# A change to a kernel

A Trainium2 kernel in Tile. Each change is traced through the code before it is run; then its result is given, and at the end why.

## The inputs

From the reference program:

~~~python
D_MODEL = 1024
BATCH = 1
SEQ = 512
DEPTH = 2
GRID_W = 64
CTX_LEN = 256
D_MIX = D_MODEL
D_FF = 2816
N_MOD = 9
EPS = 1e-6
GLA_H = 4
GLA_DK = 32
GLA_DV = 64
GLA_LORA = 16
GLA_TAU = 16.0
GLA_CHUNK = 64
SSM_H = 4
SSM_P = 64
SSM_G = 2
SSM_N = 64
SSM_CONV = 3
SSM_CHUNK = 64
SSM_DI = SSM_H * SSM_P
SSM_CONV_CH = SSM_DI + 2 * SSM_G * SSM_N
RWKV_H = 4
RWKV_N = 64
RWKV_D = RWKV_H * RWKV_N
RWKV_W_LORA = 64
RWKV_A_LORA = 64
RWKV_G_LORA = 128
RWKV_GN_EPS = 64e-5
ATT_HQ = 4
ATT_HKV = 2
ATT_GROUP = ATT_HQ // ATT_HKV
ATT_HD = 64
ATT_BLOCK = 128
ROPE_THETA = 10000.0
ROPE_AXIS_DIM = ATT_HD // 2
GLA_COLS = [GLA_H * GLA_DK, GLA_H * GLA_DK, GLA_H * GLA_DV, GLA_H * GLA_DV, GLA_LORA]
SSM_COLS = [SSM_DI, SSM_CONV_CH, SSM_H]
RWKV_COLS = [RWKV_D, RWKV_D, RWKV_D, RWKV_W_LORA, RWKV_A_LORA, RWKV_G_LORA]
ATT_COLS = [ATT_HQ * ATT_HD, ATT_HKV * ATT_HD, ATT_HKV * ATT_HD]
GROUP_COLS = [sum(GLA_COLS), sum(SSM_COLS), sum(RWKV_COLS), sum(ATT_COLS)]
~~~

The reference program's inputs, by name, type and shape:

~~~text
x: float32 [1, 512, 1024]
c: float32 [1, 1024]
ctx: float32 [1, 256, 1024]
c_ctx: float32 [1024]
norm_g: float32 [2, 3, 1024]
w_mod: float32 [2, 1024, 9216]
b_mod: float32 [2, 9216]
ffn_in: float32 [2, 2, 1024, 5632]
ffn_out: float32 [2, 2, 2816, 1024]
w_in: float32 [2, 1024, 3092]
w_out: float32 [2, 1024, 1024]
gla_w_dec: float32 [2, 2, 16, 128]
gla_b_dec: float32 [2, 2, 128]
gla_norm: float32 [2, 64]
ssm_conv_w: float32 [2, 3, 512]
ssm_conv_b: float32 [2, 512]
ssm_dt_bias: float32 [2, 2, 4]
ssm_a_log: float32 [2, 2, 4]
ssm_d: float32 [2, 4]
ssm_norm: float32 [2, 256]
rwkv_shift_mu: float32 [2, 2, 1024]
rwkv_w0: float32 [2, 2, 256]
rwkv_w_dec: float32 [2, 2, 64, 256]
rwkv_a0: float32 [2, 256]
rwkv_w_a: float32 [2, 64, 256]
rwkv_w_g: float32 [2, 128, 256]
rwkv_k_k: float32 [2, 256]
rwkv_k_a: float32 [2, 256]
rwkv_r_k: float32 [2, 4, 64]
rwkv_ln_g: float32 [2, 256]
rwkv_ln_b: float32 [2, 256]
att_q_norm: float32 [2, 64]
att_k_norm: float32 [2, 64]
~~~

## The kernel

This version passes the check below. Parts that the changes do not touch are left out, as marked.

~~~python
import math
from contextlib import ExitStack
import concourse.bass as bass
import concourse.tile as tile
from concourse import mybir
F32 = mybir.dt.float32
F32R = mybir.dt.float32r
BF16 = mybir.dt.bfloat16
I32 = mybir.dt.int32
AF = mybir.ActivationFunctionType
ALU = mybir.AluOpType
AX = mybir.AxisListType
PSUM = bass.MemoryType.PSUM
DRAM = bass.MemoryType.DRAM
L = 2
D = 1024
KD = 8
NX = 512
NC = 256
NT = 768
# ... lines 21 to 26 left out
for _n, _w in (("ng", 24), ("bm", 72), ("gb", 2), ("gn", 1), ("cw", 12), ("cb", 4), ("sd", 2), ("sn", 2),
               ("mu", 16), ("w0", 4), ("a0", 2), ("kk", 2), ("ka", 2), ("rk", 2), ("lg", 2), ("lb", 2),
# ... lines 29 to 31 left out
NV = _o
# ... lines 33 to 42 left out
class Net:
    def __init__(self, ctx, tc, A, out):
        self.ctx, self.tc, self.nc, self.A, self.out = ctx, tc, tc.nc, A, out
    def load(self, dst, src, eng=None):
        (eng or self.nc.sync).dma_start(out=dst, in_=src)
    def mm(self, out, lhsT, rhs, start=True, stop=True, skip=False):
        self.nc.tensor.matmul(out, lhsT=lhsT, rhs=rhs, start=start, stop=stop, skip_group_check=skip)
    def mm3(self, out, whi, wlo, hhi, hlo, first, last, n):
        segs = [(0, NX)] + ([(NX, NT)] if n == NT else [])
        prods = [(whi, hhi), (whi, hlo), (wlo, hhi)]
        for i, (w, h) in enumerate(prods):
            for a, b in segs:
                self.mm(out[:, a:b], w, h[:, a:b], start=first and i == 0, stop=last and i == 2)
    def split(self, hi, lo, src):
        self.nc.scalar.activation(out=hi, in_=src, func=AF.Copy)
        self.nc.vector.tensor_tensor(lo, src, hi.bitcast(F32), op=ALU.subtract)
# ... lines 59 to 61 left out
    def v(self, l, name, i=0, w=1):
        o = VEC[name] + i
        return self.vec[l][:, o:o + w]
    def rsqrt(self, pool, val, n, cap=None, tag=""):
# ... lines 66 to 69 left out
        nc.vector.tensor_scalar(t.bitcast(I32), val.bitcast(I32), 1, None, op0=ALU.logical_shift_right)
        nc.vector.tensor_scalar(r.bitcast(I32), t.bitcast(I32), -1, 0x5F3759DF, op0=ALU.mult, op1=ALU.add)
        nc.vector.tensor_scalar(hv, val, -0.5, None, op0=ALU.mult)
        for _ in range(3):
            nc.vector.tensor_tensor(t, r, hv, op=ALU.mult)
            nc.vector.tensor_tensor(t, t, r, op=ALU.mult)
            nc.vector.scalar_tensor_tensor(out=r, in0=t, scalar=1.5, in1=r, op0=ALU.add, op1=ALU.mult)
        if cap is not None:
            nc.vector.tensor_scalar(r, r, cap, None, op0=ALU.min)
        return r
    def consts(self):
        ctx, tc, nc, A = self.ctx, self.tc, self.nc, self.A
        cp = ctx.enter_context(tc.tile_pool(name="cp", bufs=1))
        self.cst = cp.tile([128, NCST], F32, name="cst")
        self.vec = [cp.tile([128, NV], F32, name=f"vec{l}") for l in range(L)]
        self.mod = [cp.tile([128, 2, 72], F32, name=f"mod{l}") for l in range(L)]
        self.gs = [cp.tile([128, 2, 24], F32, name=f"gs{l}") for l in range(L)]
        self.hg = [cp.tile([128, 2, 24], F32, name=f"hg{l}") for l in range(L)]
        self.hp = ctx.enter_context(tc.tile_pool(name="hp", bufs=1))
        self.dp = ctx.enter_context(tc.tile_pool(name="dp", bufs=1, space=DRAM))
        self.xd = self.dp.tile([KD, 128, NT], F32, name="xd")
        self.ident = self.c("id", 128)
    def new_h(self):
        hi = [self.hp.tile([128, NT], F32R, tag=f"hh{k}", name=f"hh{k}") for k in range(KD)]
        lo = [self.hp.tile([128, NT], F32R, tag=f"hl{k}", name=f"hl{k}") for k in range(KD)]
        return hi, lo
    def open_dense(self):
        st = ExitStack()
        tc = self.tc
        p = lambda **k: st.enter_context(tc.tile_pool(reuse_waits="tile", **k))
# ... lines 100 to 112 stand in the diff
        hi = pool.tile([128, nk, w], F32R, tag="whi", name="whi")
        lo = pool.tile([128, nk, w], F32R, tag="wlo", name="wlo")
# ... lines 115 to 121 stand in the diff
        nc.scalar.activation(out=self.cb, in_=self.cb, func=AF.Silu)
    def mod_tile(self, l, j):
        nc = self.nc
        w = self.mp.tile([128, D], F32, tag="wm", name="wm")
        self.load(w, self.A["w_mod"][l, j])
        for s in range(2):
# ... lines 128 to 235 stand in the diff
            for j in range(8 * i, 8 * i + 8):
                calls.append(lambda j=j: self.mod_tile(l, j))
            calls.append(lambda i=i: self.mod_done(l, i))
        return calls
    def spill_x(self, nt):
        for k in range(KD):
            self.load(self.xd[k, :, :nt], self.X[k][:, :nt])
    def reload_x(self, nt):
        for k in range(KD):
            self.load(self.X[k][:, :nt], self.xd[k, :, :nt])
    def open_mix(self):
        st = ExitStack()
        self.rp = st.enter_context(self.tc.tile_pool(name="rp", bufs=1, reuse_waits="tile"))
        self.turn = 0
        return st
    def open_first(self):
        st = ExitStack()
        p = lambda **k: st.enter_context(self.tc.tile_pool(reuse_waits="tile", **k))
        self.gx = p(name="gs", bufs=1)
        self.gw = p(name="gw", bufs=2)
        self.wq = p(name="wq", bufs=3)
        self.sp = p(name="s1", bufs=1)
        self.pj = p(name="pk", bufs=2, space=PSUM)
        self.pm = p(name="pn", bufs=2, space=PSUM)
        self.rbank = "pg"
        return st
    def open_second(self):
# ... lines 263 to 265 left out
        self.sp = p(name="s2", bufs=1)
        self.pm = p(name="pr", bufs=4, space=PSUM)
        self.pj = p(name="pa", bufs=1, space=PSUM)
# ... lines 269 to 276 left out
    def y_tile(self, y, k):
        y[k] = self.hp.tile([128, NT], F32, tag=f"hl{k}", name=f"y{k}")
        return y[k]
    BANKS = {"pg": 2, "ps": 2, "pr": 3, "pc": 2, "po": 1}
    def bank(self, tag=None):
        tag = tag or self.rbank
        return self.pm.tile([128, 512], F32, tag=tag, name=tag, bufs=self.BANKS[tag])
    def proj(self, l, name, h, n=NT):
        ti = TILES.index(name)
        hi, lo = h
        pt = self.pj.tile([128, 1024], F32, tag="pj", name="pj")
        for q in range(2):
            sl = slice(4 * q, 4 * q + 4)
            whi, wlo = self.weights(self.A["w_in"][l, ti, :, sl], 4, 128, self.wq)
            for kk in range(4):
                k = 4 * q + kk
                self.mm3(pt, whi[:, kk], wlo[:, kk], hi[k], lo[k], k == 0, k == KD - 1, n)
        return pt
    def copy(self, dst, src, eng=0):
        if eng:
            self.nc.vector.tensor_copy(dst, src)
        else:
            self.nc.scalar.activation(out=dst, in_=src, func=AF.Copy)
    def scan(self, out, src, d):
        if d:
            out, src = out[:, ::-1], src[:, ::-1]
        self.nc.vector.tensor_tensor_scan(out, self.c("rst", NT), src, 0.0, ALU.mult, ALU.add)
    def group_stats(self, sqs, sel, n, nt, tag):
        ps = self.bank(tag)
        m = n * len(sqs)
        for t in range(nt // 128):
            for i, sq in enumerate(sqs):
                self.mm(ps[:, t * m + i * n:t * m + i * n + n], sq[:, 128 * t:128 * t + 128], sel)
        return ps[:, :nt // 128 * m]
    def spread(self, r, m, i, n, nt, w, tag):
        nc = self.nc
        nb = nt // 128
        w = w.rearrange("p (t a b) -> p t a b", a=n, b=128 // n)[:, :nb]
        rv = r.rearrange("p (t m) -> p t m", m=m)[:, :, i * n:i * n + n]
        nc.scalar.activation(out=w, in_=rv.unsqueeze(3).to_broadcast([128, nb, n, 128 // n]), func=AF.Copy)
        step = 3 if nb == 6 else nb
        for t0 in range(0, nb, step):
# ... lines 319 to 322 left out
            yield slice(128 * t0, 128 * (t0 + step)), ps[:, :128 * step]
    def segs(self, nt):
        return ((0, NX), (NX, NT))[:1 if nt == NX else 2]
    def tokmajor(self, dst, src, tag, eng=0):
        for t0 in (0, 3):
            ps = self.bank(tag)
            for t in range(3):
                self.nc.tensor.transpose(ps[:, 128 * t:128 * t + 128], src[:, 128 * (t0 + t):128 * (t0 + t) + 128],
# ... lines 331 to 334 left out
    def x_gla_in(self, l, h, nt, U):
        for name, n in (("misc", NT), ("gk", NT), ("gq", nt)):
            pt = self.proj(l, name, h, n)
            t = dict(gq=U[0], gk=U[1], misc=U[2])[name]
            rows = slice(0, 32) if name == "misc" else slice(0, 128)
            self.copy(t[rows, :n], pt[rows, :n])
        self.vT = []
        for i in range(2):
            pt = self.proj(l, f"gv{i}", h)
            t = self.gw.tile([128, NT], F32, tag="w", name="gv", bufs=3)
            self.copy(t, pt[:, :NT])
            self.vT.append(self.gt(f"vT{i}", (6, 128)))
            self.tokmajor(self.vT[i], t, "pg", i)
    def x_gla_dir(self, l, d, U, nt):
# ... lines 349 to 351 left out
        bias = self.v(l, "gb", d)
        e, ls = w("e"), w("ls")
        for a, b in self.segs(NT):
            zp = self.bank("pg")
            self.mm(zp[:, :b - a], self.sw[0:16, 768 + 128 * d:896 + 128 * d], misc[0:16, a:b])
            nc.scalar.activation(out=e[:, a:b], in_=zp[:, :b - a], func=AF.Abs, bias=bias)
            nc.vector.tensor_scalar(ls[:, a:b], zp[:, :b - a], bias, 0.0, op0=ALU.add, op1=ALU.min)
        nc.scalar.activation(out=e, in_=e, func=AF.Exp, scale=-1.0)
        nc.scalar.activation(out=e, in_=e, func=AF.Ln, bias=self.c("one", 1))
# ... lines 361 to 363 left out
        nc.scalar.activation(out=P, in_=ls, func=AF.Exp, scale=1.0 / 16)
        nc.scalar.activation(out=ls, in_=ls, func=AF.Exp, scale=-1.0 / 16)
# ... lines 366 to 372 left out
        nc.gpsimd.tensor_tensor(kd.rearrange("p (c t) -> p c t", t=64), kn.rearrange("p (c t) -> p c t", t=64),
                                dec.unsqueeze(2).to_broadcast([128, 12, 64]), op=ALU.mult)
# ... lines 375 to 378 left out
        for t in range(6):
            for e in range(2):
                es = slice(64 * e, 64 * e + 64)
                for hh in range(4):
                    self.mm(pss[e][32 * hh:32 * hh + 32, 64 * t:64 * t + 64], kt[es, t, 32 * hh:32 * hh + 32],
# ... lines 384 to 386 left out
        for n, nx in zip(order, order[1:]):
# ... lines 388 to 393 left out
    def x_gla_block(self, l, b, D, yg):
        nc, gw = self.nc, self.gw
        mask = self.c("mgb", 256).rearrange("p (d t) -> p d t", d=2).unsqueeze(1).to_broadcast([128, 2, 2, 128])
        am = []
        for hh in range(4):
            hs = slice(32 * hh, 32 * hh + 32)
            pa = self.bank("pg")
            for tt in range(2):
                t = 2 * b + tt
                ts = slice(128 * t, 128 * t + 128)
                for d in range(2):
                    self.mm(pa[:, 256 * tt + 128 * d:256 * tt + 128 * d + 128], D[d][1][hs, ts], D[d][0][hs, ts])
# ... lines 406 to 409 left out
            am.append(a2)
        for hp in range(2):
            py = self.bank("pg")
            for tt in range(2):
                for e in range(2):
                    hh = 2 * hp + e
                    self.mm(py[64 * e:64 * e + 64, 128 * tt:128 * tt + 128],
                            self.vT[hp][:, 2 * b + tt, 64 * e:64 * e + 64], am[hh][:, tt])
            for c in range(4):
                n = 4 * b + c
                for e in range(2):
                    hs = slice(64 * hp + 32 * e, 64 * hp + 32 * e + 32)
                    for d in range(2):
                        self.mm(py[64 * e:64 * e + 64, 256 + 64 * c:320 + 64 * c], D[d][2][hs, n],
                                D[d][0][hs, 64 * n:64 * n + 64], d == 0, d == 1, skip=True)
# ... lines 425 to 427 left out
    def gate(self, l, name, h, nt, tag):
        nc = self.nc
        pt = self.proj(l, name, h, nt)
        g = self.gt(tag)
        nc.scalar.activation(out=g[:, :nt], in_=pt[:, :nt], func=AF.Tanh, scale=0.5)
        nc.vector.scalar_tensor_tensor(out=g[:, :nt], in0=g[:, :nt], scalar=1.0, in1=pt[:, :nt],
                                       op0=ALU.add, op1=ALU.mult)
        return g
    def x_gla_end(self, l, yg, g, y, nt):
        nc = self.nc
        nb = nt // 128
        sqs = []
        for i in range(2):
            sq = self.gt(f"cb{i}")
            nc.scalar.activation(out=sq[:, :nt], in_=yg[i][:, :nt], func=AF.Square)
            sqs.append(sq)
        st = self.group_stats(sqs, self.c("hs", 2), 2, nt, "pg")
        val = self.sp.tile([128, 24], F32, tag="val24_g", name="val")
        nc.vector.tensor_scalar(val[:, :4 * nb], st, 1.0 / 64, EPS, op0=ALU.mult, op1=ALU.add)
        rs = self.rsqrt(self.sp, val[:, :4 * nb], 4 * nb, tag="g")
        gh = self.gt("gh", (1,))
        nc.vector.tensor_scalar(gh, self.v(l, "gn"), 0.5, None, op0=ALU.mult)
        for i in range(2):
            w = self.gw.tile([128, NT], F32, tag="w", name="spr", bufs=3)
            for sl, ps in self.spread(rs, 4, i, 2, nt, w, "pg"):
                nc.vector.scalar_tensor_tensor(out=yg[i][:, sl], in0=yg[i][:, sl], scalar=gh, in1=ps,
                                               op0=ALU.mult, op1=ALU.mult)
            nc.gpsimd.tensor_tensor(self.y_tile(y, i)[:, :nt], g[i][:, :nt], yg[i][:, :nt], op=ALU.mult)
    def x_ssm_in(self, l, h, nt):
        nc = self.nc
        F = []
        for i, name in enumerate(("xs0", "xs1", "sB", "sC")):
            n = nt if name == "sC" else NT
            u = self.proj(l, name, h, n)
            cv = self.gw.tile([128, NT], F32, tag="ws", name="cv")
            nc.scalar.activation(out=cv[:, :n], in_=u[:, :n], func=AF.Identity, scale=self.v(l, "cw", 4 + i),
                                 bias=self.v(l, "cb", i))
            for a, b in self.segs(n):
# ... lines 466 to 470 left out
            nc.scalar.activation(out=f[:, :n], in_=cv[:, :n], func=AF.Tanh, scale=0.5)
            nc.vector.scalar_tensor_tensor(out=f[:, :n], in0=f[:, :n], scalar=1.0, in1=cv[:, :n],
                                           op0=ALU.add, op1=ALU.mult)
            F.append(f)
        return F
    def x_ssm(self, l, F, misc, need_ctx):
        nc, gw = self.nc, self.gw
        nt = NT if need_ctx else NX
# ... lines 479 to 486 left out
        for t in range(6):
            self.mm(pd[:, 32 * t:32 * t + 32], misc[0:32, 128 * t:128 * t + 128], self.ident[0:32, 0:32])
# ... lines 489 to 493 left out
        for d in range(2):
            nc.vector.tensor_tensor(dt[:, d], pdv, db[:, d].unsqueeze(1).to_broadcast([128, 6, 4]), op=ALU.add)
        nc.scalar.activation(out=u, in_=dt, func=AF.Abs)
        nc.scalar.activation(out=u, in_=u, func=AF.Exp, scale=-1.0)
# ... lines 498 to 510 left out
        nc.vector.tensor_tensor(u, dt, ea.unsqueeze(2).to_broadcast([128, 2, 6, 4]), op=ALU.mult)
# ... lines 512 to 525 left out
        for b in blocks:
            for g in range(2):
                gs = slice(64 * g, 64 * g + 64)
# ... lines 529 to 538 left out
        for g in range(2):
            W = self.gt("sW", (6, 2, 64))
            for d in range(2):
                last = 0 if d else 63
                sg = self.gt("sg", (6, 2, 64))
# ... lines 544 to 582 left out
        for d in range(2):
# ... lines 584 to 617 left out
            for b in blocks:
                bs = slice(256 * b, 256 * b + 256)
                for g in range(2):
                    gs = slice(64 * g, 64 * g + 64)
# ... lines 622 to 627 left out
    def x_ssm_end(self, l, F, z, y, nt):
        nc = self.nc
        nb = nt // 128
# ... lines 631 to 637 left out
                th = self.gw.tile([128, NT], F32, tag="ws", name="th")
# ... lines 639 to 641 left out
        val = self.sp.tile([128, 6], F32, tag="val6_s", name="val")
        nc.vector.tensor_scalar(val[:, :nb], st, 1.0 / 256, EPS, op0=ALU.mult, op1=ALU.add)
        rs = self.rsqrt(self.sp, val[:, :nb], nb, tag="s")
        w = self.gw.tile([128, NT], F32, tag="ws", name="spr")
        for g in range(2):
            self.y_tile(y, 2 + g)
        for sl, ps in self.spread(rs, 1, 0, 1, nt, w, "ps"):
# ... lines 649 to 654 left out
        ps = self.proj(l, name, h, n)
# ... lines 656 to 663 left out
    def sigmoid_from(self, out, src, bias=None):
# ... lines 665 to 667 left out
    def x_rwkv_consts(self, l):
# ... lines 669 to 673 left out
        self.half = self.rp.tile([128, 6], F32, tag="half", name="half")
        nc.vector.tensor_scalar(self.half, self.v(l, "w0", 0, 6), 0.5, None, op0=ALU.mult)
        self.sw = self.rp.tile([128, 1024], F32, tag="sw", name="sw")
# ... lines 677 to 684 left out
    def x_rwkv_prep(self, l, hp, r, k, v):
        nc = self.nc
        a = self.room(f"qd{hp}")
        for sl, ps in self.lora(slice(64, 128), slice(128 * hp, 128 * hp + 128), self.wa):
            nc.scalar.activation(out=a[:, sl], in_=ps, func=AF.Tanh, scale=0.5, bias=self.half[:, 4 + hp:5 + hp])
        nc.vector.tensor_scalar(a, a, 0.5, 0.5, op0=ALU.mult, op1=ALU.add)
        sq = self.t3()
        nc.scalar.activation(out=sq, in_=k, func=AF.Square, scale=self.v(l, "kk", hp))
        st = self.group_stats([sq], self.c("hs", 2), 2, NT, None)
        val = self.sp.tile([128, 12], F32, tag="val_r", name="val")
        nc.vector.tensor_scalar(val, st, 1e-30, None, op0=ALU.max)
        rs = self.rsqrt(self.sp, val, 12, 1e12, tag="r")
        kk = self.room(f"kn{hp}")
        for sl, ps in self.spread(rs, 2, 0, 2, NT, self.t3(), None):
            nc.vector.scalar_tensor_tensor(out=kk[:, sl], in0=k[:, sl], scalar=self.v(l, "kk", hp), in1=ps,
                                           op0=ALU.mult, op1=ALU.mult)
# ... lines 701 to 703 left out
        nc.gpsimd.tensor_tensor(a, a, kk, op=ALU.mult)
        return r, k, v, kk, a
    def x_rwkv_decay(self, l, hp, d):
        nc = self.nc
        ls = self.t3()
        for sl, ps in self.lora(slice(0, 64), slice(256 * d + 128 * hp, 256 * d + 128 * hp + 128), self.wa):
            nc.scalar.activation(out=ls[:, sl], in_=ps, func=AF.Tanh, scale=0.5,
                                 bias=self.half[:, 2 * d + hp:2 * d + hp + 1])
# ... lines 712 to 719 left out
    def decayed(self, d, b, kk, P, out):
# ... lines 721 to 724 left out
        i0, i1, e = (slice(1, 64), slice(0, 63), 0) if d == 0 else (slice(0, 63), slice(1, 64), 63)
# ... lines 726 to 728 left out
    def x_rwkv_n(self, hp, d, b, U, dec, nd):
        nc, gw = self.nc, self.gw
        kk, bb = U[3:]
# ... lines 732 to 738 left out
        A = gw.tile([128, 2, 4, 64], F32, tag="wb", name="ns")
        for hh in range(2):
# ... lines 741 to 748 left out
    def x_rwkv_unit(self, l, hp, d, b, U, dec, want):
        nc, rw = self.nc, self.rw
        r, k, v, kk, bb = U
# ... lines 752 to 775 left out
        for hh in range(2):
# ... lines 777 to 784 left out
        pt = self.bank()
# ... lines 786 to 790 left out
        pt = self.bank()
# ... lines 792 to 795 left out
        for c in range(4):
            for hh in range(2):
                u = 64 * (2 * c + hh)
                self.mm(pa[64:128, u:u + 64], A0[0:64, hh, c], ZV[0:64, c, hh])
        self.copy(ZV[64:128], pa[64:128].rearrange("p (c h t) -> p c h t", c=4, h=2))
        return A0, A1, ZV, ZU, R2
    def x_rwkv_inverse(self, d, nd, td, pd):
        nc = self.nc
        N = self.room("gS0", (32, 32), 96)
        X = self.room("gS1", (32, 32), 96)
        self.load(N.rearrange("p s t -> p (s t)"), nd.rearrange("b p h c s t -> (b p h c) (s t)"))
        nc.gpsimd.memset(X, 0.0)
        nc.gpsimd.memset(X.rearrange("p s t -> p (s t)")[:, ::33], 1.0)
        for s in (range(31) if d == 0 else range(31, 0, -1)):
            tt, jj = (slice(s + 1, 32), slice(0, s + 1)) if d == 0 else (slice(0, s), slice(s, 32))
            nt, nj = tt.stop - tt.start, jj.stop - jj.start
            T = self.rp.tile([96, 256], F32, tag="T", name="T")
            tv = T[:, :nt * nj].rearrange("p (a b) -> p a b", a=nt)
            nc.vector.tensor_tensor(tv, N[:, s, tt].unsqueeze(2).to_broadcast([96, nt, nj]),
                                    X[:, s, jj].unsqueeze(1).to_broadcast([96, nt, nj]), op=ALU.mult)
            nc.vector.tensor_tensor(X[:, tt, jj], X[:, tt, jj], tv, op=ALU.add)
        self.load(pd.rearrange("p h c s t -> (p h c) (s t)"), X.rearrange("p s t -> p (s t)")[48 * d:48 * d + 48])
        nc.scalar.activation(out=N, in_=X.rearrange("p t s -> p s t"), func=AF.Copy)
        self.load(td.rearrange("b p h c s t -> (b p h c) (s t)"), N.rearrange("p s t -> p (s t)"))
    def x_rwkv_solve(self, hp, d, b, unit, td, pd):
        nc, rw = self.nc, self.rw
        A0, A1, ZV, ZU, R2 = unit
        cs = slice(4 * b, 4 * b + 4)
        r1 = slice(64 + 32 * d, 96 + 32 * d)
        r2 = slice(96 - 32 * d, 128 - 32 * d)
        c2 = slice(32 - 32 * d, 64 - 32 * d)
        P1 = rw.tile([128, 2, 4, 32], F32, tag="P1", name="P1")
        for hh in range(2):
            self.load(P1[r1, hh], pd[hp, hh, cs].rearrange("c s t -> s c t"))
        for i in range(2):
            rows = slice(64 + 32 * i, 96 + 32 * i)
            for hh in range(2):
                self.load(A0[rows, hh, :, 32 * i:32 * i + 32], td[i, hp, hh, cs].rearrange("c s t -> s c t"))
        py = self.bank()
        for c in range(4):
            for hh in range(2):
                u = 32 * (2 * c + hh)
                self.mm(py[r2, u:u + 32], A0[r1, hh, c, c2], P1[r1, hh, c])
# ... lines 839 to 841 left out
        for c in range(4):
            for hh in range(2):
                u = 32 * (2 * c + hh)
                self.mm(px[r1, u:u + 32], YT[r2, u:u + 32], A0[r2, hh, c, c2])
# ... lines 846 to 848 left out
        for c in range(4):
            for hh in range(2):
                self.mm(pw[64 * hh:64 * hh + 64, 64 * c:64 * c + 64], ZU[64:128, c, hh], A0[64:128, hh, c])
# ... lines 852 to 854 left out
        for c in range(4):
            for hh in range(2):
                u = 64 * (2 * c + hh)
                self.mm(pu[64:128, u:u + 64], A0[64:128, hh, c], ZV[64:128, c, hh])
        self.copy(ZU[64:128], pu[64:128].rearrange("p (c h t) -> p c h t", c=4, h=2))
        return WT
    def x_rwkv_step(self, d, n, unit, WT, PC, H, Hn, ya, want):
# ... lines 862 to 865 left out
        hsl = [slice(0, 64), slice(64, 128)]
        if H is not None:
            self.mm(pc[64:128, 0:128], WT[:, c], H.rearrange("p h x -> p (h x)"))
# ... lines 869 to 872 left out
        for hh, hs in enumerate(hsl):
            self.mm(pc[hs, 128:192], A1[:, hh, c, 1], ZV[:, c, hh])
        if want:
            if H is not None:
                self.mm(pc[:, 192:256], H.rearrange("p h x -> p (h x)"), R2[:, c], True, False, skip=True)
            for hh, hs in enumerate(hsl):
                self.mm(pc[hs, 192:256], ZV[:, c, hh], A1[:, hh, c, 0], H is None, True, skip=True)
        for hh, hs in enumerate(hsl):
# ... lines 881 to 892 left out
    def rwkv_inverses(self, l, U):
        T = []
        for d in range(2):
# ... lines 896 to 898 left out
            T.append((td, pd))
# ... lines 900 to 905 left out
    def rwkv(self, l, U, T, ya, need_ctx):
        order = ((2, 0, 1), (2, 1, 0))
        for d in range(2):
            want = lambda b: need_ctx or b != 2
            units, PC, WT = {}, [], {}
            for hp in range(2):
                dec = self.x_rwkv_decay(l, hp, d)
                PC.append(dec[2])
# ... lines 914 to 922 left out
            for i, n in enumerate(self.chunks(d)):
# ... lines 924 to 926 left out
    def x_rwkv_end(self, l, hp, U, ya, nt):
        nc = self.nc
        nb = nt // 128
        r, k, v, kk, bb = U
        for a, b in self.segs(nt):
            mu = self.bank()
            self.mm(mu[:, :b - a], self.c("bones", 128), ya[:, a:b])
            nc.vector.scalar_tensor_tensor(out=ya[:, a:b], in0=mu[:, :b - a], scalar=-1.0 / 64, in1=ya[:, a:b],
                                           op0=ALU.mult, op1=ALU.add)
        sq = self.t3()
        nc.scalar.activation(out=sq[:, :nt], in_=ya[:, :nt], func=AF.Square)
        st = self.group_stats([sq], self.c("hs", 2), 2, nt, None)
        val = self.sp.tile([128, 12], F32, tag="val_r", name="val")
        nc.vector.tensor_scalar(val[:, :2 * nb], st, 1.0 / 64, 64e-5, op0=ALU.mult, op1=ALU.add)
        rs = self.rsqrt(self.sp, val[:, :2 * nb], 2 * nb, tag="r")
        for sl, ps in self.spread(rs, 2, 0, 2, nt, self.t3(), None):
            nc.vector.scalar_tensor_tensor(out=ya[:, sl], in0=ya[:, sl], scalar=self.v(l, "lg", hp), in1=ps,
                                           op0=ALU.mult, op1=ALU.mult)
        for a, b in self.segs(nt):
            bo = self.bank()
            self.mm(bo[:, :b - a], self.c("bones", 128), r[:, a:b])
# ... lines 948 to 951 left out
            self.mm(g[:, :b - a], self.sw[:, 512 + 128 * hp:640 + 128 * hp], self.sg[:, a:b])
            nc.vector.tensor_tensor(ya[:, a:b], ya[:, a:b], g[:, :b - a], op=ALU.mult)
    def x_att_in(self, l, name, h, n):
        pt = self.proj(l, name, h, n)
        st = self.gw.tile([128, NT], F32, tag="ws", name="stage")
        self.copy(st[:, :n], pt[:, :n])
        d = self.dp.tile([128, NT], F32, tag=f"u{l}{name}", name=f"u{l}{name}")
        self.load(d[:, :n], st[:, :n])
        self.ud[name] = d
    def x_att(self, l, y, need_ctx):
        nc = self.nc
        aw = lambda i, n: self.hp.tile([128, NT], F32, tag=f"hh{i}", name=n)
        rope = [aw(1 + i, "rope")[:, :NX] for i in range(2)]
        for i in range(2):
            self.load(rope[i], self.A["rope"][:, i])
        T = []
        for i, name in enumerate(("ak", "qA", "qB")):
            nt = NT if need_ctx or i == 0 else NX
            nb = nt // 128
            f = self.hp.tile([128, NT], F32, tag=f"hh{4 + i}", name="f")
            self.load(f[:, :nt], self.ud[name][:, :nt])
            sq = aw(0, "sq")
            nc.scalar.activation(out=sq[:, :nt], in_=f[:, :nt], func=AF.Square)
            st = self.group_stats([sq], self.c("hs", 2), 2, nt, "po")
            val = self.sp.tile([128, 12], F32, tag="val_a", name="val")
            nc.vector.tensor_scalar(val[:, :2 * nb], st, 1.0 / 64, EPS, op0=ALU.mult, op1=ALU.add)
            rs = self.rsqrt(self.sp, val[:, :2 * nb], 2 * nb, tag="a")
            w = aw(0, "spr")
            for sl, ps in self.spread(rs, 2, 0, 2, nt, w, "po"):
                nc.vector.scalar_tensor_tensor(out=f[:, sl], in0=f[:, sl], scalar=self.v(l, "qn" if i else "kn"),
                                               in1=ps, op0=ALU.mult, op1=ALU.mult)
            sw = aw(3, "swp")
            nc.vector.stream_shuffle(sw[:, :NX], f[:, :NX], [(j + 16) % 32 for j in range(32)])
            nc.gpsimd.tensor_tensor(sw[:, :NX], sw[:, :NX], rope[1], op=ALU.mult)
            nc.gpsimd.tensor_tensor(f[:, :NX], f[:, :NX], rope[0], op=ALU.mult)
            nc.gpsimd.tensor_tensor(f[:, :NX], f[:, :NX], sw[:, :NX], op=ALU.add)
            T.append(f)
        k, q = T[0], T[1:]
        vf = aw(0, "vf")
        self.load(vf, self.ud["av"])
# ... lines 992 to 995 left out
        for t in range(6 if need_ctx else 4):
            keys = [(0, NX), (NX, NT)] if t < 4 else [(NX, NT)]
            k0 = keys[0][0]
            ot = self.rw.tile([128, 4, 64], F32, tag="ot", name="ot")
            for hh in range(4):
                g = hh // 2
                gs = slice(64 * g, 64 * g + 64)
                qq = q[hh % 2]
                ps = self.pj.tile([128, 1024], F32, tag="sc", name="sc")
                for a, b in keys:
                    self.mm(ps[:, a:b], qq[gs, 128 * t:128 * t + 128], k[gs, a:b])
                mx = self.sp.tile([128, 1], F32, tag="mx_a", name="mx", bufs=2)
                nc.vector.tensor_reduce(mx, ps[:, k0:NT], axis=AX.X, op=ALU.max)
                nc.vector.tensor_scalar(mx, mx, -0.125, None, op0=ALU.mult)
                Pm = aw(hh % 2, "Pm")
                rsum = self.sp.tile([128, 1], F32, tag="rsum_a", name="rsum", bufs=2)
                nc.scalar.activation(out=Pm[:, k0:NT], in_=ps[:, k0:NT], func=AF.Exp, scale=0.125, bias=mx, accum_out=rsum)
                nc.vector.reciprocal(rsum, rsum)
                PT = aw(2 + hh % 2, "PT")
                for s0 in range(k0 // 128, 6, 3):
                    s1 = min(s0 + 3, 6)
                    pt = self.bank("po")
                    for s in range(s0, s1):
                        nc.tensor.transpose(pt[:, 128 * (s - s0):128 * (s - s0) + 128], Pm[:, 128 * s:128 * s + 128],
                                            self.ident)
                    self.copy(PT[:, 128 * s0:128 * s1], pt[:, :128 * (s1 - s0)], (s0 + hh) % 2)
                po = self.bank("po")
                for s in range(k0 // 128, 6):
                    self.mm(po[:, 0:64], PT[:, 128 * s:128 * s + 128], vT[:, s, 64 * g:64 * g + 64],
                            s == k0 // 128, s == 5)
                nc.vector.tensor_scalar(ot[:, hh], po[:, 0:64], rsum, None, op0=ALU.mult)
            pt = self.bank("po")
            for i in range(2):
                nc.tensor.transpose(pt[:, 128 * i:128 * i + 128], ot[:, 2 * i:2 * i + 2].rearrange("p h x -> p (h x)"),
                                    self.ident)
                self.copy(y[6 + i][:, 128 * t:128 * t + 128], pt[:, 128 * i:128 * i + 128])
    def mix(self, l, h, need_ctx):
        nc = self.nc
        nt = NT if need_ctx else NX
        self.ud = {}
        y = {}
        with self.open_mix():
            self.x_rwkv_consts(l)
            R = {}
            with self.open_first():
                U = [self.gt("gq"), self.gt("gk"), self.gt("misc")]
                self.x_gla_in(l, h, nt, U)
                D = [self.x_gla_dir(l, d, U, nt) for d in range(2)]
                F = self.x_ssm_in(l, h, nt)
                yg = [self.gt(n) for n in ("gq", "gk")]
                for b in (2, 0, 1) if need_ctx else (0, 1):
                    self.x_gla_block(l, b, D, yg)
# ... lines 1048 to 1050 left out
                self.wa, self.sg = R["wa"], R["lg"]
                nc.scalar.activation(out=self.wa[0:64], in_=self.wa[0:64], func=AF.Tanh)
                self.sigmoid_from(self.sg[:, :nt], self.sg[:, :nt])
                U = [self.x_rwkv_prep(l, hp, *[R[f"{n}{hp}"] for n in "rkv"]) for hp in range(2)]
                T = self.rwkv_inverses(l, U)
                for name in ("ak", "av", "qA", "qB"):
                    self.x_att_in(l, name, h, NT if name[0] == "a" else nt)
                g = [self.gate(l, f"gg{i}", h, nt, ("sW", "sg")[i]) for i in range(2)]
                self.x_gla_end(l, yg, g, y, nt)
                z = [self.gate(l, f"sz{i}", h, nt, ("dm", "F2")[i]) for i in range(2)]
                self.x_ssm_end(l, F, z, y, nt)
            with self.open_second():
                ya = [self.y_tile(y, 4 + hp) for hp in range(2)]
                self.rwkv(l, U, T, ya, need_ctx)
                for hp in range(2):
                    r, k = U[hp][:2]
                    nc.vector.scalar_tensor_tensor(out=r[:, :nt], in0=r[:, :nt], scalar=self.v(l, "rk", hp),
                                                   in1=k[:, :nt], op0=ALU.mult, op1=ALU.mult)
                    self.x_rwkv_end(l, hp, U[hp], ya[hp], nt)
                self.x_att(l, y, need_ctx)
        return y
    def run(self):
        nc, A = self.nc, self.A
        self.consts()
        with self.open_dense():
            for k in range(KD):
                self.load(self.X[k], A["x"][k])
# ... lines 1078 to 1110 stand in the diff
        Net(ctx, tc, A, out).run()
def layout(i):
    import numpy as np
    a = {}
    f = lambda z: np.ascontiguousarray(z)
# ... lines 1116 to 1121 stand in the diff
    k0 = 0
    for p, n in enumerate(PARTS):
        a[f"ffn_out{p}"] = f(wo[:, :, k0:k0 + n].transpose(0, 1, 4, 3, 2, 5))
        k0 += n
    a["w_out"] = f(i["w_out"].reshape(L, KD, 128, 4, 256).transpose(0, 3, 2, 1, 4))
    w = i["w_in"]
    g, s, r, t = 0, 784, 784 + 772, 784 + 772 + 1024
    zero = np.zeros((L, D, 108), w.dtype)
    def cols(*spans):
        return np.concatenate([w[:, :, b:b + n] if b >= 0 else zero[:, :, :n] for b, n in spans], axis=2)
    tiles = {
        "wa": cols((r + 768, 128)), "lg": cols((r + 896, 128)),
        "r0": cols((r, 128)), "r1": cols((r + 128, 128)), "k0": cols((r + 256, 128)), "k1": cols((r + 384, 128)),
        "v0": cols((r + 512, 128)), "v1": cols((r + 640, 128)),
        "misc": cols((g + 768, 16), (s + 768, 4), (-1, 108)),
        "gq": cols((g, 128)), "gk": cols((g + 128, 128)), "gv0": cols((g + 256, 128)), "gv1": cols((g + 384, 128)),
        "gg0": cols((g + 512, 128)), "gg1": cols((g + 640, 128)),
        "sz0": cols((s, 128)), "sz1": cols((s + 128, 128)), "xs0": cols((s + 256, 128)), "xs1": cols((s + 384, 128)),
        "sB": cols((s + 512, 128)), "sC": cols((s + 640, 128)),
        "qA": cols((t, 64), (t + 128, 64)), "qB": cols((t + 64, 64), (t + 192, 64)),
        "ak": cols((t + 256, 128)), "av": cols((t + 384, 128)),
    }
    a["w_in"] = f(np.stack([tiles[n] for n in TILES], axis=1).reshape(L, len(TILES), KD, 128, 128)
                  .transpose(0, 1, 3, 2, 4))
    vec = np.zeros((L, 128, NV), np.float32)
    def put(name, z):
        vec[:, :, VEC[name]:VEC[name] + z.shape[2]] = z
    col = lambda z: z.reshape(L, -1, 128).transpose(0, 2, 1)
    put("ng", col(i["norm_g"]))
    put("bm", col(i["b_mod"]))
# ... lines 1152 to 1162 left out
    for n, key in (("a0", "rwkv_a0"), ("kk", "rwkv_k_k"), ("ka", "rwkv_k_a"), ("rk", "rwkv_r_k"),
# ... lines 1164 to 1167 left out
    put("db", np.broadcast_to(i["ssm_dt_bias"].reshape(L, 1, 8), (L, 128, 8)))
    put("al", np.broadcast_to(i["ssm_a_log"].reshape(L, 1, 8), (L, 128, 8)))
    a["vec"] = f(vec)
    sw = np.zeros((L, 128, 1024), np.float32)
    sw[:, 0:64, 0:512] = i["rwkv_w_dec"].transpose(0, 2, 1, 3).reshape(L, 64, 512)
    sw[:, 64:128, 0:256] = i["rwkv_w_a"]
    sw[:, :, 512:768] = i["rwkv_w_g"]
    sw[:, 0:16, 768:1024] = i["gla_w_dec"].transpose(0, 2, 1, 3).reshape(L, 16, 256)
    a["sw"] = f(sw)
# ... lines 1177 to 1180 left out
    same = (p[:, None] // 64) == (p[None, :] // 64)
# ... lines 1182 to 1194 left out
    tok = np.arange(NX)
# ... lines 1196 to 1199 left out
    rope = np.zeros((128, 2, NX), np.float32)
# ... lines 1201 to 1207 left out
def kernel(**inputs):
# ... lines 1209 to 1213 left out
    arrays, A = {}, {}
    for name in INPUTS:
        z = np.ascontiguousarray(laid[name])
        arrays[f"in_{name}"] = z
        A[name] = nc.dram_tensor(f"in_{name}", z.shape, mybir.dt.from_np(z.dtype), kind="ExternalInput").ap()
    out = nc.dram_tensor("out_0", (KD, 128, NX), F32, kind="ExternalOutput").ap()
    with tile.TileContext(nc) as tc:
        hybrid_trunk(tc, A, out)
    r = run_bass_kernel_spmd(nc, [arrays], core_ids=[0])
    return np.ascontiguousarray(r.results[0]["out_0"].reshape(1, D, NX).transpose(0, 2, 1))
~~~

## The check

Each version is built for the chip and then run in the instruction-level simulator with its race detector on. The run must end, and the outputs must be finite and agree with the reference within bounds. A version can fail by a data race, a semaphore race, a deadlock, NaN or inf, wrong values, a read of memory that it has not written, or a refusal by the build. The simulator fills memory that was never written with NaN and refuses most reads of bytes that still belong to an earlier tile. Tile gives a tile its slot at its first write; tiles of one tag take their slots in the order in which the code first writes them, while other ready work may be reordered; a deadlock over slots is found when the kernel is built.

## Change 1, to the kernel above

~~~diff
--- before.py
+++ after.py
@@ -100,13 +100,15 @@
         self.xp = p(name="xp", bufs=1)
         self.wp = p(name="wp", bufs=2)
         self.gp = p(name="gp", bufs=1)
-        self.mp = p(name="mp", bufs=2)
-        self.ep = p(name="ep", bufs=3)
+        self.mp = p(name="mp", bufs=3)
+        self.ep = p(name="ep", bufs=4)
         self.sp = p(name="sp", bufs=2)
-        self.pj = p(name="pj", bufs=3, space=PSUM)
+        self.pj = p(name="pj", bufs=6, space=PSUM)
         self.pm = p(name="pm", bufs=2, space=PSUM)
         self.X = [self.xp.tile([128, NT], F32, name=f"X{k}") for k in range(KD)]
         return st
+    def parts(self, nt):
+        return (slice(0, NX), slice(NX, NT)) if nt == NT else (slice(0, NX // 2), slice(NX // 2, NX))
     def weights(self, src, nk, w, pool=None):
         pool = pool or self.wp
         raw = pool.tile([128, nk, w], F32, tag="wraw", name="wraw")
@@ -115,7 +117,16 @@
         self.load(raw, src)
         self.split(hi, lo, raw)
         return hi, lo
-    def silu_c(self):
+    def product(self, w, sl, h, sg, nk):
+        whi, wlo = w
+        hi, lo = h
+        pt = self.pj.tile([128, 512], F32, tag="pj", name="pt")
+        o = pt[:, :sg.stop - sg.start]
+        for k in range(nk):
+            for i, (a, b) in enumerate(((whi, hi), (whi, lo), (wlo, hi))):
+                self.mm(o, a[:, k, sl], b[k][:, sg], start=k == 0 and i == 0, stop=k == nk - 1 and i == 2)
+        return o
+    def silu_c(self, first=False):
         nc = self.nc
         self.cb = self.mp.tile([128, 2, D], F32, tag="cb", name="cb", bufs=1)
         self.load(self.cb, self.A["cc"].unsqueeze(0).to_broadcast([128, 2, D]))
@@ -128,108 +139,127 @@
             junk = self.mp.tile([128, D], BF16, tag="junk", name="junk", bufs=1)
             nc.vector.scalar_tensor_tensor(out=junk, in0=w, scalar=1.0, in1=self.cb[:, s], op0=ALU.mult, op1=ALU.mult,
                                            accum_out=self.mod[l][:, s, j:j + 1])
-    def mod_done(self, l, i):
-        nc = self.nc
-        m = self.mod[l]
-        b = self.v(l, "bm", 8 * i, 8)
-        sl = m[:, :, 8 * i:8 * i + 8]
-        nc.vector.tensor_tensor(sl, sl, b.unsqueeze(1).to_broadcast([128, 2, 8]), op=ALU.add)
-        n, kind = divmod(i, 3)
+    def mod_done(self, l, i, k=0, n=8):
+        nc = self.nc
+        o = 8 * i + k
+        sl = self.mod[l][:, :, o:o + n]
+        wide = lambda z: z.unsqueeze(1).to_broadcast([128, 2, n])
+        nc.vector.tensor_tensor(sl, sl, wide(self.v(l, "bm", o, n)), op=ALU.add)
+        sub, kind = divmod(i, 3)
+        g = slice(8 * sub + k, 8 * sub + k + n)
         if kind == 1:
-            g = self.v(l, "ng", 8 * n, 8)
-            nc.vector.scalar_tensor_tensor(out=self.gs[l][:, :, 8 * n:8 * n + 8], in0=sl, scalar=1.0,
-                                           in1=g.unsqueeze(1).to_broadcast([128, 2, 8]), op0=ALU.add, op1=ALU.mult)
+            nc.vector.scalar_tensor_tensor(out=self.gs[l][:, :, g], in0=sl, scalar=1.0,
+                                           in1=wide(self.v(l, "ng", 8 * sub + k, n)), op0=ALU.add, op1=ALU.mult)
         if kind == 2:
-            nc.vector.tensor_scalar(self.hg[l][:, :, 8 * n:8 * n + 8], sl, 1.0 if n == 1 else 0.5, None, op0=ALU.mult)
-    def norm(self, l, n, nt):
-        nc = self.nc
-        acc = self.ep.tile([128, NT], F32, tag="acc", name="acc", bufs=1)
-        nc.scalar.activation(out=acc[:, :nt], in_=self.X[0][:, :nt], func=AF.Square)
+            nc.vector.tensor_scalar(self.hg[l][:, :, g], sl, 1.0 if sub == 1 else 0.5, None, op0=ALU.mult)
+    def first_mods(self):
+        nc = self.nc
+        ct = self.mp.tile([128, KD, 2], F32, tag="ct", name="ct", bufs=1)
+        self.load(ct, self.A["ct"])
+        nc.scalar.activation(out=ct, in_=ct, func=AF.Silu)
+        ps = self.pm.tile([128, 512], F32, tag="pm", name="mps")
+        for k in range(KD):
+            self.mod_tile(0, 8 + k)
+            self.mod_done(0, 1, k, 1)
+            w = self.mp.tile([128, KD, 128], F32, tag="wm", name="wm")
+            self.load(w, self.A["w_mod0"][k])
+            for kk in range(KD):
+                self.mm(ps[:, 2 * k:2 * k + 2], w[:, kk], ct[:, kk], kk == 0, kk == KD - 1)
+            nc.vector.tensor_copy(self.mod[0][:, :, k:k + 1], ps[:, 2 * k:2 * k + 2].unsqueeze(2))
+            self.mod_done(0, 0, k, 1)
+    def norm_sums(self, sg):
+        nc = self.nc
+        n = sg.stop - sg.start
+        acc = self.ep.tile([128, 512], F32, tag="acc", name="acc", bufs=1)
+        nc.scalar.activation(out=acc[:, :n], in_=self.X[0][:, sg], func=AF.Square)
         for k in range(1, KD):
-            sq = self.ep.tile([128, NT], F32, tag="e", name="sq")
-            nc.scalar.activation(out=sq[:, :nt], in_=self.X[k][:, :nt], func=AF.Square)
-            nc.vector.tensor_tensor(acc[:, :nt], acc[:, :nt], sq[:, :nt], op=ALU.add)
-        nb = nt // 128
+            sq = self.ep.tile([128, 512], F32, tag="e", name="sq")
+            nc.scalar.activation(out=sq[:, :n], in_=self.X[k][:, sg], func=AF.Square)
+            nc.vector.tensor_tensor(acc[:, :n], acc[:, :n], sq[:, :n], op=ALU.add)
+        nb = n // 128
         ps = self.pm.tile([128, 512], F32, tag="pm", name="ps")
         for t in range(nb):
             self.mm(ps[:, t:t + 1], acc[:, 128 * t:128 * t + 128], self.c("one", 1))
-        val = self.sp.tile([128, 6], F32, tag="val", name="val")
+        val = self.sp.tile([128, 4], F32, tag="val", name="val")
         nc.vector.tensor_scalar(val[:, :nb], ps[:, :nb], 1.0 / D, EPS, op0=ALU.mult, op1=ALU.add)
         r = self.rsqrt(self.sp, val[:, :nb], nb)
-        rb = self.pj.tile([128, 1024], F32, tag="pj", name="rb")
+        rb = self.pm.tile([128, 512], F32, tag="pm", name="rb")
         for t in range(nb):
             self.mm(rb[:, 128 * t:128 * t + 128], r[:, t:t + 1].to_broadcast([128, 128]), self.ident)
-        hi, lo = self.new_h()
+        return rb[:, :n]
+    def norm_apply(self, l, n, sg, rb, h, k):
+        nc = self.nc
+        s = 0 if sg.start < NX else 1
+        w = sg.stop - sg.start
+        t1 = self.ep.tile([128, 512], F32, tag="e", name="t1")[:, :w]
+        nc.vector.tensor_tensor(t1, self.X[k][:, sg], rb, op=ALU.mult)
+        nc.scalar.activation(out=t1, in_=t1, func=AF.Identity, scale=self.gs[l][:, s, 8 * n + k:8 * n + k + 1],
+                             bias=self.mod[l][:, s, 24 * n + k:24 * n + k + 1])
+        self.split(h[0][k][:, sg], h[1][k][:, sg], t1)
+    def norm(self, l, n, sg, h):
+        rb = self.norm_sums(sg)
         for k in range(KD):
-            t1 = self.ep.tile([128, NT], F32, tag="e", name="t1")
-            nc.vector.tensor_tensor(t1[:, :nt], self.X[k][:, :nt], rb[:, :nt], op=ALU.mult)
-            for s, (a, b) in enumerate(((0, NX), (NX, NT))[:1 if nt == NX else 2]):
-                nc.scalar.activation(out=t1[:, a:b], in_=t1[:, a:b], func=AF.Identity,
-                                     scale=self.gs[l][:, s, 8 * n + k:8 * n + k + 1],
-                                     bias=self.mod[l][:, s, 24 * n + k:24 * n + k + 1])
-            self.split(hi[k][:, :nt], lo[k][:, :nt], t1[:, :nt])
-        return hi, lo
-    def resid(self, l, n, j, ps, nt):
-        nc = self.nc
-        for s, (a, b) in enumerate(((0, NX), (NX, NT))[:1 if nt == NX else 2]):
-            nc.vector.scalar_tensor_tensor(out=self.X[j][:, a:b], in0=ps[:, a:b],
-                                           scalar=self.hg[l][:, s, 8 * n + j:8 * n + j + 1],
-                                           in1=self.X[j][:, a:b], op0=ALU.mult, op1=ALU.add)
-    def ffn(self, l, f, h, nt, side):
-        nc = self.nc
-        hi, lo = h
+            self.norm_apply(l, n, sg, rb, h, k)
+    def resid(self, l, n, j, o, sg):
+        s = 0 if sg.start < NX else 1
+        self.nc.vector.scalar_tensor_tensor(out=self.X[j][:, sg], in0=o, scalar=self.hg[l][:, s, 8 * n + j:8 * n + j + 1],
+                                            in1=self.X[j][:, sg], op0=ALU.mult, op1=ALU.add)
+    def out_product(self, l, n, src, g, nk, segs):
+        for jp in range(4):
+            w = self.weights(src[jp], nk, 256)
+            for jj in range(2):
+                for sg in segs:
+                    o = self.product(w, slice(128 * jj, 128 * jj + 128), g, sg, nk)
+                    self.resid(l, n, 2 * jp + jj, o, sg)
+    def out_and_norm(self, l, n, src, g, nk, nt, nxt):
+        h = self.new_h() if nxt else None
+        for sg in self.parts(nt):
+            self.out_product(l, n, src, g, nk, [sg])
+            if nxt:
+                self.norm(*nxt, sg, h)
+        return h
+    def x_ffn_in(self, g, i, w, h, sg):
+        nc = self.nc
+        a, b = [self.product(w, slice(128 * half, 128 * half + 128), h, sg, KD) for half in range(2)]
+        sa = self.ep.tile([128, 512], F32, tag="e", name="sa")[:, :sg.stop - sg.start]
+        nc.scalar.activation(out=sa, in_=a, func=AF.Silu)
+        nc.vector.tensor_tensor(sa, sa, b, op=ALU.mult)
+        self.split(g[0][i][:, sg], g[1][i][:, sg], sa)
+    def ffn(self, l, f, h, nt, side, nxt):
         n = 2 * f
         m0 = 0
         per = -(-len(side) // 22)
+        segs = self.parts(nt)
         for part, np_ in enumerate(PARTS):
-            g = []
+            g = ([], [])
             for i in range(np_):
-                m = m0 + i
-                whi, wlo = self.weights(self.A["ffn_in"][l, f, m], KD, 256)
-                ps = []
-                for half in range(2):
-                    pt = self.pj.tile([128, 1024], F32, tag="pj", name="pt")
-                    for k in range(KD):
-                        sl = slice(128 * half, 128 * half + 128)
-                        self.mm3(pt, whi[:, k, sl], wlo[:, k, sl], hi[k], lo[k], k == 0, k == KD - 1, nt)
-                    ps.append(pt)
-                sa = self.ep.tile([128, NT], F32, tag="e", name="sa")
-                nc.scalar.activation(out=sa[:, :nt], in_=ps[0][:, :nt], func=AF.Silu)
-                nc.vector.tensor_tensor(sa[:, :nt], sa[:, :nt], ps[1][:, :nt], op=ALU.mult)
-                ghi = self.gp.tile([128, NT], F32R, tag=f"gh{i}", name="ghi")
-                glo = self.gp.tile([128, NT], F32R, tag=f"gl{i}", name="glo")
-                self.split(ghi[:, :nt], glo[:, :nt], sa[:, :nt])
-                g.append((ghi, glo))
-                for _ in range(per):
+                for q in range(2):
+                    g[q].append(self.gp.tile([128, NT], F32R, tag=f"g{'hl'[q]}{i}", name="g"))
+            for i0 in ([0, 2, 3, 4, 5] if part == 0 else range(np_)):
+                ms = (0, 1) if part == 0 and i0 == 0 else (i0,)
+                ws = [self.weights(self.A["ffn_in"][l, f, m0 + i], KD, 256) for i in ms]
+                for sg in segs:
+                    for i, w in zip(ms, ws):
+                        self.x_ffn_in(g, i, w, h, sg)
+                for _ in range(per * len(ms)):
                     if side:
                         side.pop(0)()
-            for jp in range(4):
-                whi, wlo = self.weights(self.A[f"ffn_out{part}"][l, f, jp], np_, 256)
-                for jj in range(2):
-                    pt = self.pj.tile([128, 1024], F32, tag="pj", name="pt")
-                    for k in range(np_):
-                        sl = slice(128 * jj, 128 * jj + 128)
-                        self.mm3(pt, whi[:, k, sl], wlo[:, k, sl], g[k][0], g[k][1], k == 0, k == np_ - 1, nt)
-                    self.resid(l, n, 2 * jp + jj, pt, nt)
+            src = self.A[f"ffn_out{part}"][l, f]
+            if part < 3:
+                self.out_product(l, n, src, g, np_, segs)
             m0 += np_
         while side:
             side.pop(0)()
-    def w_out(self, l, yr, nt):
+        return self.out_and_norm(l, n, src, g, np_, nt, nxt)
+    def w_out(self, l, yr, nt, nxt):
         y = ([], [])
         for k in range(KD):
-            hi = self.hp.tile([128, NT], F32R, tag=f"hh{k}", name="yh")
-            lo = self.gp.tile([128, NT], F32R, tag=f"g{'hl'[k % 2]}{k // 2}", name="yl")
-            self.split(hi[:, :nt], lo[:, :nt], yr[k][:, :nt])
+            hi = self.gp.tile([128, NT], F32R, tag=f"g{'hl'[k % 2]}{k // 2}", name="yh")
+            lo = self.hp.tile([128, NT], F32R, tag=f"hh{k}", name="yl")
             y[0].append(hi)
             y[1].append(lo)
-        for jp in range(4):
-            whi, wlo = self.weights(self.A["w_out"][l, jp], KD, 256)
-            for jj in range(2):
-                pt = self.pj.tile([128, 1024], F32, tag="pj", name="pt")
-                for k in range(KD):
-                    sl = slice(128 * jj, 128 * jj + 128)
-                    self.mm3(pt, whi[:, k, sl], wlo[:, k, sl], y[0][k], y[1][k], k == 0, k == KD - 1, nt)
-                self.resid(l, 1, 2 * jp + jj, pt, nt)
+            self.split(hi[:, :nt], lo[:, :nt], yr[k][:, :nt])
+        return self.out_and_norm(l, 1, self.A["w_out"][l], y, KD, nt, nxt)
     def mods(self, l, groups):
         calls = []
         for i in groups:
@@ -1078,33 +1108,31 @@
             self.load(self.cst, A["cst"])
             for l in range(L):
                 self.load(self.vec[l], A["vec"][l])
+            h = self.new_h()
+            rbs = [self.norm_sums(sg) for sg in self.parts(NT)]
             self.silu_c()
-            for f in self.mods(0, (0, 1)):
-                f()
-            h = self.norm(0, 0, NT)
-            self.ffn(0, 0, h, NT, self.mods(0, range(2, 9)))
-            h = self.norm(0, 1, NT)
+            self.first_mods()
+            for sg, rb in zip(self.parts(NT), rbs):
+                for k in range(KD):
+                    self.norm_apply(0, 0, sg, rb, h, k)
+            h = self.ffn(0, 0, h, NT, self.mods(0, range(2, 9)), (0, 1))
             self.spill_x(NT)
         y = self.mix(0, h, True)
         with self.open_dense():
             self.reload_x(NT)
             self.silu_c()
-            self.w_out(0, y, NT)
-            h = self.norm(0, 2, NT)
-            self.ffn(0, 1, h, NT, self.mods(1, range(0, 3)))
-            h = self.norm(1, 0, NT)
-            self.ffn(1, 0, h, NT, self.mods(1, range(3, 9)))
-            h = self.norm(1, 1, NT)
+            h = self.w_out(0, y, NT, (0, 2))
+            h = self.ffn(0, 1, h, NT, self.mods(1, range(0, 3)), (1, 0))
+            h = self.ffn(1, 0, h, NT, self.mods(1, range(3, 9)), (1, 1))
             self.spill_x(NX)
         y = self.mix(1, h, False)
         with self.open_dense():
             self.reload_x(NX)
-            self.w_out(1, y, NX)
-            h = self.norm(1, 2, NX)
-            self.ffn(1, 1, h, NX, [])
+            h = self.w_out(1, y, NX, (1, 2))
+            self.ffn(1, 1, h, NX, [], None)
             for k in range(KD):
                 self.load(self.out[k], self.X[k][:, :NX])
-INPUTS = ["x", "cc", "w_mod", "ffn_in", "ffn_out0", "ffn_out1", "ffn_out2", "ffn_out3", "w_in", "w_out", "vec", "sw",
+INPUTS = ["x", "cc", "ct", "w_mod", "w_mod0", "ffn_in", "ffn_out0", "ffn_out1", "ffn_out2", "ffn_out3", "w_in", "w_out", "vec", "sw",
           "cst", "rope"]
 def hybrid_trunk(tc, A, out):
     with ExitStack() as ctx:
@@ -1116,6 +1144,8 @@
     a["x"] = f(np.concatenate([i["x"][0].T, i["ctx"][0].T], axis=1).reshape(KD, 128, NT))
     a["cc"] = f(np.stack([i["c"][0], i["c_ctx"]]))
     a["w_mod"] = f(i["w_mod"].transpose(0, 2, 1).reshape(L, 72, 128, D))
+    a["ct"] = f(a["cc"].reshape(2, KD, 128).transpose(2, 1, 0))
+    a["w_mod0"] = f(i["w_mod"][0, :, :D].reshape(KD, 128, KD, 128).transpose(2, 1, 0, 3))
     wi = i["ffn_in"].reshape(L, 2, KD, 128, 2, 22, 128)
     a["ffn_in"] = f(wi.transpose(0, 1, 5, 3, 2, 4, 6).reshape(L, 2, 22, 128, KD, 256))
     wo = i["ffn_out"].reshape(L, 2, 22, 128, 4, 256)
~~~

### Trace

1. The hunks, in order.
 - `open_dense`: `mp` goes from 2 to 3 bufs and `ep` from 3 to 4. `pj` goes from 3 to 6 bufs, with tiles now [128, 512]. `pm` stays at 2. `parts(nt)` gives two column slices.
 - `product` is new: one `pj` bank per (128 outputs, column slice). `silu_c` gains an unused argument.
 - `mod_done` takes a sub-range `k, n`.
 - `first_mods` is new: it computes shift group 0 by matmul into a `pm` tile `mps`, with `ct` and `w_mod0` as inputs.
 - `norm` is split into `norm_sums` (returns `rb`, moved from `pj` to `pm`) and `norm_apply`; the `e`, `acc` and `val` tiles shrink.
 - `resid`, `out_product`, `out_and_norm`, `x_ffn_in` and `ffn` work per column slice. `w_out` swaps the homes of hi and lo.
 - `run`: new order, with both `norm_sums` calls before `first_mods` and all `norm_apply` calls after it.
 - `INPUTS` and `layout`: `ct` and `w_mod0` are added.

2. PSUM banks in the dense phase. `pj` is 6 tiles of 512 fp32, which is 2 KiB or one bank each, so 6 banks. `pm` has one tag, "pm", with 2 bufs, so 2 banks. The sum is 8, and the Trainium skill's PSUM page gives 8 banks per partition. It fits with nothing to spare.

3. SBUF. `wm` gains one 4 KiB buffer and `ct` adds 64 bytes. `e` goes from 3 × 3 KiB to 4 × 2 KiB and `acc` from 3 to 2 KiB. Net growth is about 2 KiB, and the width of `cst` is left out, so no total can be formed.

4. `product`. For k = 0, i = 0 `start` is set; for k = nk − 1, i = 2 `stop` is set. Each output tile is alone in its bank, so a start flag clears no other open group. Widths are 512 and 256 for NT, and 256 and 256 for NX. `s = 0 if sg.start < NX else 1` gives 0 for starts 0 and 256 and 1 for start 512. Right.

5. `first_mods` values. `w_mod0[k]` is [pin, kk, pout] after `.transpose(2, 1, 0, 3)`, so `lhsT=w[:, kk]` contracts over pin and gives output 128k + pout. `ct[p, kk, s]` is `cc[s, 128kk + p]`. The out slice `ps[:, 2k:2k+2]` holds s = 0, 1; `unsqueeze(2)` makes [128, 2, 1], matching `self.mod[0][:, :, k:k + 1]`. `mod_done(0, 1, k, 1)` uses o = 8 + k and writes `gs` column k. Both inputs are in `INPUTS` and `layout`. The values are right if the instructions run.

6. Slots of tag "pm" in the first dense block, in order of first write. `rbs = [self.norm_sums(sg) for sg in self.parts(NT)]` runs twice before `self.first_mods()`.
 - sg = 0:512: `ps` takes slot A, read by the `tensor_scalar` into `val`, then free.
 - The same call: `rb` (call it rb0) takes slot B. It is returned and remains to be read.
 - sg = 512:768: `ps` takes slot A, read into `val`, then free.
 - The same call: `rb` (rb1) takes slot A. It is returned too.
 - `first_mods`: `ps = self.pm.tile([128, 512], F32, tag="pm", name="mps")` is the fifth tile. It is first written by the matmul for k = 0, and needs A or B.

7. Question: can rb0 or rb1 be freed before `mps` is written? Their only readers are in `norm_apply`: `nc.vector.tensor_tensor(t1, self.X[k][:, sg], rb, op=ALU.mult)`, eight times for each. That multiply reads no modulation value, so reordering could lift it ahead of `first_mods`. The code position alone therefore does not settle it; the slots of `t1` decide.

8. Slots of tag "e": `ep` has bufs=4 and `t1` has no override. The `sq` tiles of both `norm_sums` calls use this tag earlier and are freed by the adds into `acc`. Then `t1` for sg0, k = 0, 1, 2, 3 takes the four slots and those four multiplies can run. `t1` for k = 4 needs the slot of k = 0 (or of k = 1 to 3).
 That slot is free only after `self.split(h[0][k][:, sg], h[1][k][:, sg], t1)`, which follows the in-place activation with `scale=self.gs[l][:, s, 8 * n + k:...]` and `bias=self.mod[l][:, s, 24 * n + k:...]`. With l = 0, n = 0, k = 0 the bias is `mod[0][:, 0, 0]`.

9. Who writes `mod[0][:, :, 0]`? `nc.vector.tensor_copy(self.mod[0][:, :, k:k + 1], ps[:, 2 * k:2 * k + 2].unsqueeze(2))`, from `mps`, then `mod_done(0, 0, k, 1)` adds the bias. No other writer of columns 0 to 7 remains: `run` no longer calls `self.mods(0, (0, 1))`, and the side list starts at group 2. So the activation for each of k = 0 to 3 waits for its `mps` column.

10. The cycle is closed:
 - the first `mps` matmul waits for slot A or B;
 - slot B waits for the sg0 multiplies up to k = 7;
 - the k = 4 multiply waits for an "e" slot;
 - that slot waits for an activation at k ≤ 3;
 - that activation waits for `mod[0]` from `mps`.
 Slot A is no escape: rb1's readers are the sg1 `t1` tiles, first written after all eight sg0 tiles of the same tag. Four "e" slots against eight readers leave four short, so no reordering helps.

11. `out_and_norm` within `w_out`. The `yl` tiles sit in `hh{k}` with one buf, and the next `h` wants `hh{k}` after slice 0, while slice 1's products still read `yl`. Question: another cycle? Slice 1 needs `wp`, `pj`, and `resid` into X columns 512:768, disjoint from the columns 0:512 that norm reads. None of these is held by the stalled norm, so slice 1 may go ahead, free `yl` and release the write, provided dependencies on X go by range. No certain fault here.

12. `ffn` order. `per` is ceil(63/22) = 3. Part 0 has 2+1+1+1+1 = 6 units, so 18 calls, and group 2 (9 calls) is done before the first `resid`. The `while side` loop drains before `out_and_norm`, so `gs` and `mod` for `nxt` are written first. Two weight pairs live at once for `ms = (0, 1)` fit `wp` bufs=2. `PARTS` itself is left out.

13. Weighing. Values, bank count and later ordering hold as far as the printed lines show. The fault of steps 6 to 10 stands in the first dense block and is independent of schedule: `rb0` and `rb1` occupy both "pm" slots while `mps` needs one to produce what frees them. The forecast is a slot deadlock, found while the kernel is built, before any value is computed.

Verdict before the run: it deadlocks (chance of passing: 4 in 100).

### Result

The version deadlocked.

~~~text
DeadlockException: Deadlock detected!
Tile t1_415 (needed by I-416, InstTensorTensor from kernel.py::195) is waiting for a slot of tag 'e' of pool 'ep' (bufs=4); all of that tag's slots are held by t1_395, t1_400, t1_405, t1_410.
Tile mps_234 (needed by I-245, InstMatmult from kernel.py::49) is waiting for a slot of tag 'pm' of pool 'pm' (bufs=2); all of that tag's slots are held by rb_177, rb_225.
Tile whi_756 (needed by I-759, InstActivation from kernel.py::57) is waiting for a slot of tag 'whi' (without tag= or offset=, a tile's tag is its name) of pool 'wp' (bufs=2); all of that tag's slots are held by whi_488, whi_494.
Tile wm_295 (needed by I-296, InstDMACopy from kernel.py::47) is waiting for a slot of tag 'wm' (without tag= or offset=, a tile's tag is its name) of pool 'mp' (bufs=3); all of that tag's slots are held by wm_243, wm_263, wm_283.
Tile wraw_1019 (needed by I-1022, InstDMACopy from kernel.py::47) is waiting for a slot of tag 'wraw' (without tag= or offset=, a tile's tag is its name) of pool 'wp' (bufs=2); all of that tag's slots are held by wraw_755, wraw_885.
If the tiles on a line above must be live at the same time, raise bufs= for their tag or give some of them another tag.
  line 1250, in kernel: with tile.TileContext(nc) as tc:
~~~

## Trying a fix

Steps 6 to 10 found this fault. The message shows `mps_234` refused tag 'pm' by `rb_177` and `rb_225`, and `t1_415` refused tag 'e' by `t1_395`, `t1_400`, `t1_405` and `t1_410`. The repair gives `mps` a bank outside the two held; the six-slot tag "pj" is still unused there, so all eight banks stay as allotted.

~~~diff
--- before.py
+++ after.py
@@ -158,5 +158,5 @@
         self.load(ct, self.A["ct"])
         nc.scalar.activation(out=ct, in_=ct, func=AF.Silu)
-        ps = self.pm.tile([128, 512], F32, tag="pm", name="mps")
+        ps = self.pj.tile([128, 512], F32, tag="pj", name="mps")
         for k in range(KD):
             self.mod_tile(0, 8 + k)
~~~

`mps` becomes the first tile of tag "pj", so it waits for nobody, its columns reach `mod[0]`, and the four `t1` tiles drain while both `rb` tiles wait. The bank total stays 8, and `product` has five further slots until the last `tensor_copy`. The lines for 'whi', 'wraw' and 'wm' look like followers of this cycle. The main remaining risk is the overlap of `yl` and the new `h` in `w_out`, hidden so far. Chance of passing: 86 in 100.

The patched version passed the check.

The run confirms that moving `mps` to "pj" breaks the cycle and that no second slot deadlock or wrong value was behind it; the `yl` placement in `hh{k}`, the risk that the forecast named, passed unchanged. The patched version was not run on a chip. The patch cures the fault and keeps the whole change, giving up one of the six "pj" slots until the last `tensor_copy` out of `mps`.

## Why change 1 failed

The rule, which follows from a tile getting its slot at its first write: a tile whose result the readers of held tiles need, directly or through a slot that they wait for, must find a slot while those tiles are held. Before the change nothing could close such a cycle. `norm` took `rb` from the three-buffer "pj" and read it within the same call, and `mod_tile` and `mod_done` filled the modulation earlier without a PSUM tile.

On a chip. The build stops while the instructions are being ordered, so no program exists and nothing reaches a chip.

The trace in hindsight. Steps 6 to 10 decided it and hold: two held `rb` tiles, `mps` as the fifth "pm" tile, and four "e" slots against eight readers. The failing run settles the doubt of step 7: reordering could not free an `rb` early. Step 11 left the placement of `yl` in `hh{k}` as a question; the patched version kept that placement and passed, so slice 1 does go ahead of the stalled `norm`. Step 3 could form no total, because the width of `cst` is left out, and step 12 leaned on the unprinted `PARTS`; the patched version passed with both as they are.

To carry over. When tiles stay held for later readers while other tiles of their tag are written, find the slot that each of those other tiles can take. Then check whether the readers of the held tiles wait, directly or through the slots of another tag, on a result made in a tile that finds none.
